# Hybrid block: two gated FFNs around attention, mLSTM and SSD branches

A Trainium2 kernel in Tile, and a series of changes to it. Each change is traced through the code, then its result is given.

The kernel keeps the residual as a [128, 8, 576] tile, runs a gated FFN, a mixer with attention, mLSTM and SSD branches, and a second FFN. Large products use a seven-product Strassen-like scheme over half blocks, each operand split into a high and a low F32R part. `stream` walks the uses of these products: `fetch_sums` and `fetch` load weights into `wx` and `wr` tiles, `operand` splits them into `ph` and `pl` tiles five uses ahead, and TensorE accumulates into the `acc` banks that VectorE and ScalarE evacuate. In the FFN, finished hidden tiles of tag `g` become the `T2` operands through queued jobs, and the last 256 rows of `wout` are multiplied directly. Tile adds all semaphores and hands out each tag's slots in the order of first writes.

## The inputs

The reference program's inputs, by name, type and shape:

~~~text
x_prompt: float32 [1, 512, 1024]
x_sample: float32 [1, 64, 1024]
cache_attn_k: float32 [1, 1, 512, 8, 64]
cache_attn_v: float32 [1, 1, 512, 8, 64]
state_ssd: float32 [1, 1, 16, 64, 128]
state_ssd_conv: float32 [1, 1, 3, 2048]
state_mlstm_c: float32 [1, 1, 4, 128, 128]
state_mlstm_n: float32 [1, 1, 4, 128]
state_mlstm_m: float32 [1, 1, 4]
norm_ffn1: float32 [1, 1024]
w_ffn1_in: float32 [1, 1024, 8192]
w_ffn1_out: float32 [1, 4096, 1024]
norm_mix: float32 [1, 1024]
w_in: float32 [1, 1024, 9752]
ssd_conv_w: float32 [1, 4, 2048]
ssd_conv_b: float32 [1, 2048]
ssd_dt_bias: float32 [1, 16]
ssd_a_log: float32 [1, 16]
ssd_d: float32 [1, 16]
ssd_norm: float32 [1, 1024]
attn_rel_bias: float32 [1, 257, 8]
mlstm_gate_bias: float32 [1, 8]
mlstm_norm: float32 [1, 512]
w_proj_ssd: float32 [1, 1024, 1024]
w_proj_attn: float32 [1, 512, 1024]
w_proj_mlstm: float32 [1, 512, 1024]
w_out: float32 [1, 1024, 1024]
norm_ffn2: float32 [1, 1024]
w_ffn2_in: float32 [1, 1024, 8192]
w_ffn2_out: float32 [1, 4096, 1024]
final_norm: float32 [1024]
~~~

## The kernel

This version passes the check below. Parts that the changes do not touch are left out, as marked.

~~~python
from collections import deque
from contextlib import ExitStack, contextmanager, nullcontext
from functools import partial
import numpy as np
import concourse.bass as bass
import concourse.tile as tile
from concourse import mybir
from concourse.masks import make_identity
F32 = mybir.dt.float32
F32R = mybir.dt.float32r
AF = mybir.ActivationFunctionType
ALU = mybir.AluOpType
AX = mybir.AxisListType
T = 576
TP = 512
HALVES = ((0, 256), (256, 320))
CH = [(0, 128), (128, 128), (256, 128), (384, 128), (512, 64)]
NB = 51
NS = 123
FH = 288
NPLAIN = 4
BUFS = {"g": 9, "t": 5, "P": 4, "Q": 2, "bias": 2}
FBUFS = {"P": 5, "g": 5, "s": 3}
WBUFS = {"wr": 5, "wx": 4, "wy": 2, "ph": 6, "pl": 6}
PBUFS = {"s": 2, "x": 2, "v": 1}
NWARM = 14
AHEAD = 5
EVAC = 300
NGATES = {10: 0, 11: 4}
STAY = (8, 9, 10, 11)
ORDER = [(c[0], int(c[1])) for c in "a0 a1 m0 s0 a2 a3 s1 m1 s2 m2 s3 m3".split()]
TC = {"schedule_with_timeline_sim": True}
C_G1, C_GM, C_GS, C_G2, C_GF = 0, 8, 16, 24, 32
C_D = 40
C_CW = 48
C_CB = 112
C_ML = 128
C_GB = 132
C_AL = 183
C_M0 = 134
C_CS = 135
C_N = 203
O_Z, O_X, O_B, O_C, O_DT = 0, 1024, 2048, 2560, 3072
O_AQ, O_AK, O_AV = 3088, 3600, 4112
O_MQ, O_MK, O_MV, O_MO, O_MI, O_MF = 4624, 5136, 5648, 6160, 6672, 6676
O_GS, O_GA, O_GM = 6680, 7704, 8728
class Rows(list):
    def __getitem__(self, at):
        p, k, t = at
        return super().__getitem__(k)[p, t]
class Hybrid:
    def __init__(self, ctx, tc, I, O):
        self.tc, self.nc, self.I, self.O = tc, tc.nc, I, O
        self.op = None
        self.stay = {}
        self.plan = []
        self.splan = []
        self.ahead = {}
        self.pin = {}
        self.b_i = 0
        self.jobs, self.gap, self.side = deque(), 0, iter(())
        nc = self.nc
        self.const = ctx.enter_context(tc.tile_pool(name="const", bufs=1))
        self.dram = ctx.enter_context(tc.tile_pool(name="scr", bufs=1, space=bass.MemoryType.DRAM))
        c = self.const
        self.R1 = c.tile([128, 8, T], F32, name="R1")
        self.rs = c.tile([128, T], F32, name="rs")
        self.small = ctx.enter_context(tc.tile_pool(name="small", bufs=8, reuse_waits="tile"))
        self.wt = ctx.enter_context(tc.tile_pool(name="wt", bufs=1, reuse_waits="tile"))
        self.xs = self.dram.tile([128, 8, T], F32, name="xs")
        self.ys = [self.dram.tile([128, T], F32, name=f"ys{i}") for i in range(16)]
        self.gs = [self.dram.tile([128, T], F32, name=f"gs{i}") for i in range(24)]
        self.scr = self.dram.tile([24, T], F32, name="scr_rows")
    @contextmanager
    def pools(self, name, **which):
        with ExitStack() as s:
            for n, kw in which.items():
                kw = kw or {}
                setattr(self, n, s.enter_context(self.tc.tile_pool(name=name + n, bufs=1, reuse_waits="tile", **kw)))
            yield
    PS = dict(space=bass.MemoryType.PSUM)
    def operand_tiles(self, pool):
        TG, ops = {}, {}
        for group in ((self.T_X1,), (self.T_X4,), (self.T_X3, self.T_A11), (self.T_A22,), (self.T_A21, self.T_X2)):
            n = len(group)
            hl = [pool.tile([128, n, 4, FH], F32R, name=f"T{p}{n}{group[0]}") for p in "HL"]
            TG[group[0]] = hl
            for i, t in enumerate(group):
                ops[t] = [v[:, i, :, :] for v in hl]
        return TG, ops
    def pair_of(self, pool, shape, names):
        return [pool.tile(shape, F32R, name=n) for n in names]
    @contextmanager
    def ffn_phase(self, name):
        with self.wide(name), self.pools(name, tp=None, wp=None):
            self.mixer = False
            self.TG, self.T = self.operand_tiles(self.tp)
            self.hidden = ExitStack()
            self.hidden_tiles(name)
            yield
            self.hidden.close()
    @contextmanager
    def wide(self, name):
        with self.pools(name, acc=self.PS, psp=self.PS):
            self.pbufs = {"x": 2}
            self.banks, self.bank_i = 6, 0
            yield
    def hidden_tiles(self, name):
        self.hidden.close()
        self.hidden.enter_context(self.pools(name, yp=dict(side="right"), qp=dict(side="right")))
        self.sqp = self.qp, {"na": 1, "sq": 2}
        self.YH, self.YL = self.pair_of(self.yp, [128, 8, T], ("YH", "YL"))
    def t(self, tag, shape=(128, T)):
        pool = self.gp if tag == "g" else self.fp
        return pool.tile(list(shape), F32, name=tag, tag=tag, bufs=BUFS[tag])
    def P(self, shape=(128, T)):
        pool, bufs = (self.fp, BUFS["P"]) if self.mixer else (self.wp, FBUFS["P"])
        return pool.tile(list(shape), F32, name="P", tag="P", bufs=bufs)
    def Q(self, shape=(128, 5, 128)):
        return self.fp.tile(list(shape), F32, name="Q", tag="Q", bufs=BUFS["Q"])
    def unit(self, shape, tag, bufs):
        return self.fp.tile(list(shape), F32, name=tag, tag=tag, bufs=bufs)
    def b(self, step, r0):
        i = 2 + self.b_i % 2 * 3
        self.b_i += 1
        self.nc.scalar.dma_start(self.R1[:, i:i + 2, :], self.rows(r0, 128, step))
        return [self.R1[:, i + j, :] for j in range(3)]
    def bank(self):
        i = self.bank_i % self.banks
        self.bank_i += 1
        return self.acc.tile([128, 512], F32, name="acc", tag=f"acc{i}", bufs=1)
    def half_bank(self, i):
        return self.acc.tile([128, 512], F32, name="acc", tag=f"acc{i}", bufs=1)[:, :FH]
    def ps(self, tag):
        return self.psp.tile([128, 512], F32, name="ps_" + tag, tag=tag, bufs=self.pbufs[tag])
    def squares(self, tag):
        pool, bufs = self.sqp
        if pool is self.op:
            return self.op.tile([128, T], F32, name=bufs[tag], tag=bufs[tag], bufs=2)[:, :320]
        if pool is self.wp:
            o = self.ring("wr") if tag == "na" else pool.tile([128, T], F32, name="g", tag="g", bufs=FBUFS["g"])
            return o[:, :320]
        return pool.tile([128, 320], F32, name=tag, tag=tag, bufs=bufs[tag])
    def sm(self):
        return self.small.tile([128, 8], F32, name="sm", tag="sm")
    def setup(self):
        nc, c = self.nc, self.const
        self.cst = c.tile([128, C_N], F32, name="cst")
        self.ones = c.tile([128, 128], F32, name="ones")
        nc.gpsimd.memset(self.ones, 1.0)
        self.mhalf = c.tile([128, 1], F32, name="mhalf")
# ... lines 152 to 156 left out
        self.ident = c.tile([128, 128], F32, name="ident")
        make_identity(nc, self.ident)
        self.mask = c.tile([128, 128], F32, name="mask")
        nc.gpsimd.affine_select(out=self.mask, in_=self.ones, compare_op=ALU.is_ge, fill=0.0,
                                base=0, pattern=[[1, 128]], channel_multiplier=-1)
        self.zero = c.tile([128, 3], F32, name="zero")
        nc.gpsimd.memset(self.zero, 0.0)
    def weights(self, desc):
        nc = self.nc
        if desc in self.ahead:
            return self.ahead.pop(desc)
        i = len(self.plan)
        self.plan.append(desc)
        out = []
        for c in range(0, 1024, 512):
            w = self.ring("wr")
            nc.sync.dma_start(w, self.I["wblk"][i][:, c:c + 512])
            out.append(self.parts(w))
        return out
    def ring(self, tag, dt=F32, shape=(128, 512)):
        pool = self.gp if tag == "wy" else self.wt
        return pool.tile(list(shape), dt, name=tag, tag=tag, bufs=WBUFS[tag])
    def parts(self, src):
        n = src.shape[1]
        return self.split(src, self.ring("ph", F32R)[:, :n], self.ring("pl", F32R)[:, :n])
    def col(self, name, n0):
        return (name, 0, 1024, n0, 128), [(0, 128, 8)]
    def matmuls(self, ps, h, parts, c0, step, nk, xh, xl, k0):
        nc = self.nc
        a, n = HALVES[h]
# ... lines 187 to 193 left out
    def gemm(self, tiles, xh, xl, k0=0, half_major=False, order=(0, 1)):
# ... lines 195 to 207 left out
        for desc, outs in tiles:
            wt = self.weights(desc)
            for c0, evac in outs:
                for h in range(2):
# ... lines 212 to 214 left out
                    evac(h, ps[:, :n], slice(a, a + n))
    def split(self, src, hi, lo):
        self.nc.scalar.copy(hi, src)
        self.nc.vector.tensor_tensor(lo, src, hi.bitcast(F32), op=ALU.subtract)
        return hi, lo
    def sumsq(self, x, k, h, acc, first=None):
# ... lines 221 to 227 left out
        nc.vector.tensor_tensor(acc[:, :n], acc[:, :n], sq[:, :n], op=ALU.add)
    def rsqrt(self, r, src, m, scale, eps=1e-6):
        nc = self.nc
        first = nc.vector.tensor_scalar(r[:, :m], src, scale, eps, op0=ALU.mult, op1=ALU.add)
        second = nc.gpsimd.tensor_tensor(r[:, :m], r[:, :m], self.mhalf.broadcast_to([128, m]), op=ALU.pow)
        return first.ins, second.ins
    def total(self, sqs, n, pt):
        for c in range((n + 127) // 128):
            L = min(128, n - c * 128)
            for i, sq in enumerate(sqs):
                last = self.nc.tensor.matmul(pt[:L, c:c + 1], sq[:, c * 128:c * 128 + L], self.ones[:, 0:1],
                                             start=(i == 0), stop=(i == len(sqs) - 1))
        return last.ins
    def spread(self, pt, n):
        nc = self.nc
        r = self.sm()
        m = n // 128
        first = self.rsqrt(r, pt[:, :m], m, 1.0 / 1024)
        if n % 128:
            nc.vector.tensor_scalar(r[:64, m:m + 1], pt[:64, m:m + 1], 1.0 / 1024, 1e-6, op0=ALU.mult, op1=ALU.add)
            nc.gpsimd.tensor_tensor(r[:64, m:m + 1], r[:64, m:m + 1], self.mhalf[:64], op=ALU.pow)
        ps = self.ps("x")
        for c in range((n + 127) // 128):
            L = min(128, n - c * 128)
            nc.tensor.matmul(ps[:, c * 128:c * 128 + L], r[:L, c:c + 1].broadcast_to([L, 128]), self.ident[:L, :L],
                             start=True, stop=True)
        return ps, first
    def scaled(self, x, g0, hi, lo, k, sl, tile=False):
        nc = self.nc
        g = self.cst[:, g0 + k:g0 + k + 1]
        x = x if tile else x[:, k, sl]
        nc.scalar.activation(hi[:, k, sl], x, AF.Copy, scale=g)
        nc.vector.scalar_tensor_tensor(lo[:, k, sl], x, g, hi[:, k, sl].bitcast(F32),
                                       op0=ALU.mult, op1=ALU.subtract)
    def norm(self, x, g0, hi, lo):
        nc = self.nc
        with self.tc.high_priority(offset=1500):
            for h, (a, n) in enumerate(HALVES):
# ... lines 266 to 271 left out
                self.total([acc], n, pt)
                nc.scalar.copy(self.rs[:, sl], self.spread(pt, n)[0][:, :n])
    def norm_first(self, x, g0, hi, lo, pin):
        nc, tc = self.nc, self.tc
        after = []
        for h, (a, n) in enumerate(HALVES):
            sl = slice(a, a + n)
            sq = self.s0.tile([128, 8, n], F32, name="sq0", tag=f"sq{h}")
            pt = self.ps("x")
            with ExitStack() as order:
                for i in after:
                    order.enter_context(tc.issue_after(i))
                for k in range(8):
                    self.scaled(x, g0, hi, lo, k, sl)
                    nc.gpsimd.tensor_tensor(sq[:, k, :], x[:, k, sl], x[:, k, sl], op=ALU.mult)
                    if k:
                        nc.vector.tensor_tensor(sq[:, 0, :], sq[:, 0, :], sq[:, k, :], op=ALU.add)
                with tc.high_priority(offset=1500):
                    last = self.total([sq[:, 0, :]], n, pt)
                    if h == 0:
                        self.pin[pin] = last
                    ps, after = self.spread(pt, n)
                    nc.scalar.copy(self.rs[:, sl], ps[:, :n])
    def norm_out(self, x, g0, out):
        nc = self.nc
        with self.tc.high_priority(offset=1500):
            for h in (1, 0):
                a, n = HALVES[h]
                sl = slice(a, a + n)
                acc = self.squares("na")
                pt = self.ps("x")
                for k in range(8):
                    if h == 0 and k == 7:
                        sq = self.squares("sq")
                        nc.scalar.activation(sq[:, :n], x[:, k, sl], AF.Square)
                        self.total([acc, sq], n, pt)
                    else:
                        self.sumsq(x, k, h, acc)
                    nc.scalar.activation(x[:, k, sl], x[:, k, sl], AF.Copy, scale=self.cst[:, g0 + k:g0 + k + 1])
                if h:
                    self.total([acc], n, pt)
                    ps, _ = self.spread(pt, n)
                    rb = self.rs[:, :320]
                    nc.scalar.copy(rb, ps[:, :n])
                else:
                    r = self.sm()
                    self.rsqrt(r, pt[:, :2], 2, 1.0 / 1024)
        tr = [self.bank() for _ in range(4)]
        for k in range(8):
            for c in range(2):
                nc.tensor.transpose(tr[2 * c + k // 4][:, (k % 4) * 128:(k % 4 + 1) * 128],
                                    x[:, k, c * 128:(c + 1) * 128], self.ident)
        for i in range(4):
            o = self.ring("wr")
            if i % 2:
                nc.vector.tensor_scalar(o, tr[i], r[:, i // 2:i // 2 + 1], None, op0=ALU.mult)
            else:
                nc.scalar.activation(o, tr[i], AF.Copy, scale=r[:, i // 2:i // 2 + 1])
            eng = nc.sync if i % 2 else nc.scalar
            eng.dma_start(out[0][i // 2 * 128:(i // 2 + 1) * 128, i % 2 * 512:(i % 2 + 1) * 512], o)
        a, n = HALVES[1]
        sl = slice(a, a + n)
        for k in range(8):
            eng = nc.gpsimd if k % 2 else nc.vector
            eng.tensor_tensor(x[:, k, sl], x[:, k, sl], rb, op=ALU.mult)
            if k % 4 == 3:
                nc.sync.dma_start(out[1].rearrange("(k p) t -> p k t", p=128)[:, k - 3:k + 1, :], x[:, k - 3:k + 1, sl])
    def operands(self, x, g0, kk):
        nc = self.nc
        put = lambda src, t: self.split(src, *(v[:, :, kk, :] for v in self.TG[t]))
        buf = lambda tag: self.op.tile([128, 2, FH], F32, name=tag, tag=tag, bufs=2)
        b1, b2 = buf("xk"), buf("xk")
        for xk, k in ((b1, kk), (b2, kk + 4)):
            nc.vector.scalar_tensor_tensor(xk.rearrange("p h t -> p (h t)"), x[:, k, :],
                                           self.cst[:, g0 + k:g0 + k + 1], self.rs, op0=ALU.mult, op1=ALU.mult)
        put(b1[:, 0:1, :], self.T_X4)
        put(b2[:, 1:2, :], self.T_X1)
        d1 = buf("xd")
        nc.vector.tensor_tensor(d1, b1, b2[:, 1:2, :].broadcast_to([128, 2, FH]), op=ALU.subtract)
        put(d1, self.T_X3)
        d2 = buf("xd")
        nc.vector.tensor_tensor(d2[:, 0, :], b1[:, 1, :], b1[:, 0, :], op=ALU.subtract)
        nc.vector.tensor_tensor(d2[:, 1, :], b2[:, 0, :], b1[:, 0, :], op=ALU.subtract)
        put(d2, self.T_A21)
        d3 = buf("xd")[:, 0:1, :]
        nc.vector.tensor_tensor(d3, b2[:, 1:2, :], b2[:, 0:1, :], op=ALU.subtract)
        put(d3, self.T_A22)
    T_X3, T_A11, T_A21, T_X2, T_A22, T_X4, T_X1 = range(7)
    def fetch_sums(self, desc):
        nc = self.nc
        i = len(self.splan)
        self.splan.append(desc)
        w = desc[4] * 128
        src = self.I["sblk"][i].rearrange("p (q c) -> p q c", q=4)[:, :, :w]
        x12 = self.ring("wx", shape=(128, 2, 512))[:, :, :w]
        nc.sync.dma_start(x12, src[:, 0:2, :])
        return {"x12": x12, "src": src}, lambda: nc.gpsimd.dma_start(x12, src[:, 1:3, :], accum_op=ALU.add)
    def fetch(self, raw):
        for q in (2, 3, 0) if self.mixer else (0, 2, 3):
            raw[q] = self.ring("wr")[:, :raw["src"].shape[2]]
            self.nc.sync.dma_start(raw[q], raw["src"][:, q, :])
    def operand(self, raw, t):
        x12 = raw["x12"]
        add = lambda o, one, two: self.nc.gpsimd.tensor_tensor(o, one, two, op=ALU.add)
        if not self.mixer:
            if t in (self.T_X3, self.T_X4):
                add(x12[:, 0, :], x12[:, 0, :], raw[2 if t == self.T_X3 else 3])
            x3 = x4 = x12[:, 0, :]
        else:
            if t in (self.T_X3, self.T_X4) and "x3" not in raw:
                raw["x3"], raw["x4"] = self.ring("wy"), self.ring("wy")
                add(raw["x3"], x12[:, 0, :], raw[2])
                add(raw["x4"], raw["x3"], raw[3])
            x3, x4 = raw.get("x3"), raw.get("x4")
        return self.parts({self.T_X1: x12[:, 0, :], self.T_X2: x12[:, 1, :], self.T_X3: x3, self.T_X4: x4,
                           self.T_A11: raw[0], self.T_A22: raw[2], self.T_A21: raw[3]}[t])
    def stream(self, seq, order, banks):
        uses = [(n - d, t) for n in range(len(seq) + 1) for d, t in order if 0 <= n - d < len(seq)]
        raw, ops, st, begin = {}, {}, {}, {}
        def make(n, t):
            for m in range(n, min(n + 3, len(seq))):
                if m not in raw:
                    raw[m], begin[m] = self.fetch_sums(seq[m][0])
                if m in begin and (m < n + 2 or t == self.T_X3):
                    begin.pop(m)()
                if m < n + 2 and 0 not in raw[m]:
                    self.fetch(raw[m])
            ops[n, t] = self.operand(raw[n], t)
        for i, (n, t) in enumerate(uses):
            for u in uses[(i + AHEAD if i else 0):i + AHEAD + 1]:
                make(*u)
            _, moving, on = seq[n]
            o = st.setdefault(n, {})
            first = t in (self.T_X1, self.T_X4, self.T_A11)
            if first:
                o[t] = self.half_bank(banks(n)[t])
            ps = o[{self.T_X4: self.T_X4, self.T_A21: self.T_X4, self.T_A11: self.T_A11}.get(t, self.T_X1)]
            self.product(ps, ops.pop((n, t)), moving[t], first)
            with nullcontext() if self.mixer else self.tc.high_priority(offset=EVAC):
                on(t, ps)
            if t == self.T_X2:
                del raw[n], st[n]
    def pairs(self, seq):
        nc = self.nc
        order = ((0, self.T_X1), (0, self.T_A11), (1, self.T_A22), (0, self.T_X4), (0, self.T_X3), (1, self.T_X2),
                 (0, self.T_A21))
        H = (slice(0, FH), slice(FH, T))
        def tmp(ps, scale):
            o = self.gp.tile([128, FH], F32, name="uv", tag="uv", bufs=4)
            with self.tc.high_priority(offset=EVAC):
                nc.scalar.activation(o, ps, AF.Copy, scale=scale)
            return o
        def emit(ps, scale, other=None, op=None):
            def go(dst, a=0, b=FH, func=None):
                with self.tc.high_priority(offset=EVAC):
                    if other is None:
                        nc.scalar.activation(dst, ps[:, a:b], func or AF.Copy, scale=scale)
                        return
                    nc.vector.scalar_tensor_tensor(dst, ps[:, a:b], scale, other[:, a:b], op0=ALU.mult, op1=op)
                if func:
                    nc.scalar.activation(dst, dst, func)
            return go
        def pair(tiles, done):
            ((name, c1), s1, put1), ((_, c2), s2, put2) = tiles
            o = {}
            def on(t, ps):
                if t == self.T_X1:
                    o["v"] = tmp(ps, s1)
                elif t == self.T_X4:
                    o["m6"] = tmp(ps, s2)
                elif t == self.T_A11:
                    put1(1, H[1], emit(ps, s1, o["v"], ALU.add))
                elif t == self.T_X3:
                    o["u"] = tmp(ps, s2)
                elif t == self.T_A21:
                    put2(1, H[1], emit(ps, s2, o["u"], ALU.subtract))
                elif t == self.T_A22:
                    put2(0, H[0], emit(ps, -s2, o["m6"], ALU.add))
                else:
                    put1(0, H[0], emit(ps, s1))
                    if done:
                        done()
            return (name, 0, c1, c2, 4), self.T, on
        self.stream([pair(*p) for p in seq], order, lambda n: {self.T_X1: n % 2, self.T_X4: 2, self.T_A11: 2})
# ... lines 456 to 465 left out
    def drain(self):
        for _ in self.side:
            pass
        for job in self.jobs:
            for _ in job:
                pass
        self.jobs.clear()
    def plain(self, tiles, half_major=False):
        def evac(scale, put):
            def go(h, ps, sl):
                def emit(dst, a=0, b=None, func=None):
                    b = ps.shape[1] if b is None else b
                    self.nc.vector.scalar_tensor_tensor(dst, ps[:, a:b], scale, self.rs[:, sl.start + a:sl.start + b],
                                                        op0=ALU.mult, op1=ALU.mult)
                    if func:
                        self.nc.scalar.activation(dst, dst, func)
                put(h, sl, emit)
            return go
# ... lines 484 to 495 left out
    def swiglu(self, done):
        nc = self.nc
        s = {}
        def on(t, ps):
            if t == self.T_X1:
                s["g"] = self.wp.tile([128, 2, FH], F32, name="g", tag="g", bufs=FBUFS["g"])
                nc.scalar.copy(s["g"][:, 1, :], ps)
            elif t == self.T_A11:
                nc.vector.tensor_tensor(s["g"][:, 1, :], ps, s["g"][:, 1, :], op=ALU.add)
            elif t in (self.T_X3, self.T_X4):
                s[t] = self.P((128, FH))
                nc.scalar.copy(s[t], ps)
            elif t == self.T_A22:
                a = s[self.T_X4]
                nc.vector.tensor_tensor(a, a, ps, op=ALU.subtract)
                nc.scalar.activation(a, a, AF.Silu)
            elif t == self.T_A21:
                a = s[self.T_X3]
                nc.vector.tensor_tensor(a, ps, a, op=ALU.subtract)
                nc.scalar.activation(a, a, AF.Silu)
                nc.gpsimd.tensor_tensor(s["g"][:, 1, :], s["g"][:, 1, :], a, op=ALU.mult)
            else:
                nc.vector.tensor_tensor(s["g"][:, 0, :], ps, s[self.T_X4], op=ALU.mult)
                done(s["g"])
        return on
    def residual(self, x, m, done):
        parts = {self.T_X1: (0, 1, 0.5), self.T_A11: (0, 1, 0.5), self.T_X3: (1, 1, -0.5), self.T_X4: (1, 0, 0.5),
                 self.T_A22: (1, 0, -0.5), self.T_A21: (1, 1, 0.5), self.T_X2: (0, 0, 0.5)}
        def on(t, ps):
            e, h, scale = parts[t]
            o = x[:, 2 * m + e, h * FH:(h + 1) * FH]
            self.nc.vector.scalar_tensor_tensor(o, ps, scale, o, op0=ALU.mult, op1=ALU.add)
            if t == self.T_X2 and done:
                done()
        return on
    def hidden_operands(self, kk, b1, b2):
        nc = self.nc
        put = lambda src, t: self.split(src, *(v[:, kk, :] for v in self.T2[t]))
        sub = lambda o, one, two: nc.vector.tensor_tensor(o, one, two, op=ALU.subtract)
        (b11, b12), (b21, b22) = ((b[:, 0, :], b[:, 1, :]) for b in (b1, b2))
        put(b22, self.T_X1)
        yield 1
        for t, b in ((self.T_A11, b12), (self.T_X3, b11)):
            d = self.P((128, FH))
            sub(d, b, b22)
            put(d, t)
            yield 1
        put(b11, self.T_X4)
        yield 1
        for t, one, two in ((self.T_A22, b22, b21), (self.T_A21, b12, b11), (self.T_X2, b21, b11)):
            sub(one, one, two)
            put(one, t)
            yield 1
    def rest(self, k, h):
        return [v[:, 3, :] for v in self.T2[(self.T_X1, self.T_A11, self.T_X4, self.T_A22)[2 * k + h]]]
    def hidden_parts(self, k, g):
        for h in range(2):
            self.split(g[:, h, :], *self.rest(k, h))
            yield 1
    def ffn(self, x, g0, win, wout, name, last=(0, 1)):
        nc = self.nc
        rs = self.rs
        def evac_a(box):
            def go(h, ps, sl):
                s = self.op.tile([128, 320], F32, name="s", tag="s", bufs=FBUFS["s"])
                n = ps.shape[1]
                nc.vector.tensor_tensor(s[:, :n], ps, rs[:, sl], op=ALU.mult)
                nc.scalar.activation(s[:, :n], s[:, :n], AF.Silu)
                nc.gpsimd.tensor_tensor(s[:, :n], s[:, :n], rs[:, sl], op=ALU.mult)
                box[h] = s
            return go
        def evac_b(box):
            def go(h, ps, sl):
                n = ps.shape[1]
                if h == 0:
                    box["g"] = self.wp.tile([128, 2, FH], F32, name="g", tag="g", bufs=FBUFS["g"])
                g = box["g"].rearrange("p h t -> p (h t)")
                nc.vector.tensor_tensor(g[:, sl], ps, box[h][:, :n], op=ALU.mult)
            return go
        def evac_o(ot):
            def go(h, ps, sl):
                nc.vector.scalar_tensor_tensor(x[:, ot, sl], ps, 0.5, x[:, ot, sl], op0=ALU.mult, op1=ALU.add)
            return go
        def at(c, j):
            return (8 * c + (j if c == 3 and j > 5 else j % 2 * (3 if c == 3 else 4) + j // 2)) * 128
        boxes = [{} for _ in range(NPLAIN)]
        tiles = []
        for j, box in enumerate(boxes):
            tiles.append(((win, 0, 1024, at(0, j), 128), [(0, evac_a(box))]))
            tiles.append(((win, 0, 1024, 4096 + at(0, j), 128), [(0, evac_b(box))]))
        with self.pools(name, op=None):
            self.gemm(tiles[:3], self.YH, self.YL, half_major=True)
# ... lines 588 to 591 left out
        def second_tiles():
            self.hidden.close()
            self.hidden.enter_context(self.pools(name, yp=dict(side="right")))
            _, self.T2 = self.operand_tiles(self.yp)
        second_tiles()
        got, free = {}, [True]
        def flush():
            if not free[0]:
                return
            for c, j in sorted(got):
                if c == 3 and j > 5:
                    self.jobs.append(self.hidden_parts(j - 6, got.pop((c, j))))
                elif j % 2 == 0 and (c, j + 1) in got:
                    self.jobs.append(self.hidden_operands(j // 2, got.pop((c, j)), got.pop((c, j + 1))))
                    if j == 6:
                        free[0] = False
        def unit(c, j):
            def done(g):
                got[c, j] = g
                flush()
            return (win, 0, 4096 + at(c, j), at(c, j), 4), self.T, self.swiglu(done)
        def out(c, m):
            def done():
                free[0] = True
                flush()
            return ((wout, 1024 * c, 256 * m, 256 * m + 128, 3 if c == 3 else 4), self.T2,
                    self.residual(x, m, done if m == 3 else None))
        for j, box in enumerate(boxes):
            got[0, j] = box["g"]
        flush()
        seq = [unit(0, j) for j in range(NPLAIN, 8)]
        for c in range(1, 4):
            seq += [unit(c, j) for j in range(2)] + [out(c - 1, m) for m in range(4)] + [unit(c, j) for j in range(2, 8)]
        seq += [out(3, m) for m in range(4)]
        order = ((0, self.T_X1), (1, self.T_A22), (0, self.T_A11), (1, self.T_A21), (0, self.T_X3), (1, self.T_X2),
                 (0, self.T_X4))
        self.stream(seq, order, lambda n: {self.T_X1: n % 3, self.T_A11: 3, self.T_X4: 4 + n % 2})
        self.drain()
        wt = {}
        for n, halves in [(n, (0, 1)) for n in range(6)] + [(n, (h,)) for h in last for n in (6, 7)]:
            m = n // 4
            if m not in wt:
                wt[m] = self.weights((wout, 3840, 256, m * 512, 512))
            for h in halves:
                ps = self.bank()[:, :FH]
                for k, (hi, lo) in enumerate(wt[m]):
                    th, tl = self.rest(k, h)
                    wsl = slice(n % 4 * 128, n % 4 * 128 + 128)
                    for i, (w, t) in enumerate(((hi, th), (hi, tl), (lo, th))):
                        nc.tensor.matmul(ps, w[:, wsl], t, start=(k == 0 and i == 0), stop=(k == 1 and i == 2))
                evac_o(n)(h, ps, slice(h * FH, (h + 1) * FH))
        self.sqp = self.wp, None
    def gates(self, pre):
        nc, TM = self.nc, self.TM
        view = lambda i, w: self.R1[:, i, 0:5 * w].rearrange("p (c w) -> p c w", w=w)
        X, u, d, p, q = view(1, 24), view(2, 20), view(3, 20), view(4, 20), view(5, 20)
        nc.gpsimd.memset(X[64:128, 4, :], 0.0)
        ps = self.ps("x")
        for c, (a, n) in enumerate(CH):
            nc.tensor.transpose(ps[:n, c * 24:(c + 1) * 24], pre[0:24, a:a + n], self.ident[0:24, 0:24])
# ... lines 652 to 654 left out
        S = X[:, :, 0:20]
# ... lines 656 to 694 left out
        ms = self.small.tile([128, 8], F32, name="ms", tag="ms", bufs=1)
# ... lines 696 to 711 left out
        mo = self.small.tile([128, 2], F32, name="mo", tag="mo", bufs=1)
# ... lines 713 to 723 left out
    def rows(self, r0, n, step=0):
        return bass.AP(self.scr.tensor, self.scr.offset + r0 * T, [[0, n]] + [[step * T, 2]] * bool(step) + [[1, T]])
    def attn_gemm(self, i):
        nc = self.nc
        out, count = {}, {}
        def put(then):
            def go(h, sl, emit):
                if then not in out:
                    out[then] = self.t("g")
                emit(out[then][:, sl])
                count[then] = count.get(then, 0) + 1
                if count[then] == 2 and then != "q":
                    nc.sync.dma_start(self.O[then][i * 128:(i + 1) * 128, :], out[then])
            return go
        tiles = [(("w_in", O_AQ + i * 128), 0.125, put("q")),
                 (("w_in", O_AK + i * 128), 1.0, put("k")), (("w_in", O_AV + i * 128), 1.0, put("v"))]
        return tiles, out
    def tok_major(self, src, dst, c0=0, s0=512):
        nc = self.nc
        ps = self.ps("x")
# ... lines 744 to 751 left out
    def attn(self, i, t):
        nc = self.nc
        q, kT, vT = t["q"], t["k"], t["v"]
        H = (slice(0, 64), slice(64, 128))
# ... lines 756 to 772 left out
        def scaled(P, nk, total):
            r = self.sm()
            nc.vector.reciprocal(r[:, 0:1], total)
            nc.scalar.activation(P[:, :nk], P[:, :nk], AF.Copy, scale=r[:, 0:1])
        def turned(P, nk):
            PT = self.Q()
            for k0 in range(0, nk, 512):
                pt = self.ps("x")
                n = min(512, nk - k0)
                L = min(n, 128)
# ... lines 783 to 824 left out
        for c in range(4):
            PT = [turned(P, 128 * (c + 1)) for P in Ps]
# ... lines 827 to 835 left out
        PT = turned(Ps[0], 576)
# ... lines 837 to 848 left out
        def put(key, func=None):
            def go(hf, sl, emit):
                if key not in out:
                    out[key] = self.t("g")
                emit(out[key][:, sl], func=func)
            return go
# ... lines 855 to 858 left out
    def ml(self, h, t):
# ... lines 860 to 872 left out
        D = self.P()
# ... lines 874 to 895 left out
        C = None
        for c, (a, n) in enumerate(CH):
            if c == 4:
                C = C0
# ... lines 900 to 914 left out
            C = C2
# ... lines 916 to 978 left out
        def zed(j, col):
            return ("w_in", col), 1.0, lambda h, sl, emit: emit(self.R1[:, j, sl])
# ... lines 981 to 984 left out
    def ssd(self, g, t):
# ... lines 986 to 1013 left out
        for j in range(2):
# ... lines 1015 to 1078 left out
            D = self.cst[:, C_D + 2 * g + j:C_D + 2 * g + j + 1]
# ... lines 1080 to 1096 left out
            R = self.R1[:, j, :]
# ... lines 1098 to 1130 left out
    def merge(self):
        nc, tc = self.nc, self.tc
        def rows():
            return [Rows(self.mp.tile([128, T], F32R, name=f"Y{v}", tag=f"{v}{i}", bufs=1) for i in range(8)) for v in "HL"]
        ys = [self.mp.tile([128, T], F32, name="y", tag="y", bufs=4) for _ in range(4)]
        YH, YL = rows()
        merged = self.mp.tile([128, 8, T], F32, name="merged")
        ZH, ZL = [Rows(self.xp.tile([128, T], F32R, name=f"Z{v}{i}") for i in range(8)) for v in "HL"]
        def load(src, eng=nc.gpsimd):
            y = ys.pop() if ys else self.mp.tile([128, T], F32, name="y", tag="y", bufs=4)
            eng.dma_start(y, src)
            return y
# ... lines 1143 to 1153 left out
        def put(n, branch):
# ... lines 1155 to 1165 left out
            return go
        def heads(*which, eng=nc.gpsimd):
            for i in which:
                y = load(self.ys[i], eng)
                if i < 4:
                    self.split(y, YH[:, i, :], YL[:, i, :])
                else:
                    self.scaled(y, C_ML - 4, YH, YL, i, slice(0, T), tile=True)
        def half(branch, which):
            w = ("w_proj_attn", "w_proj_mlstm")[branch - 1]
            for m in which:
                self.gemm([((w, 0, 512, m * 256, 256), [(e * 128, put(2 * m + e, branch)) for e in range(2)])],
                          YH, YL, k0=4 * branch - 4)
        def ssd(which):
            for k in which:
                y = load(self.ys[8 + k])
                nc.vector.scalar_tensor_tensor(y, y, self.cst[:, C_GS + k:C_GS + k + 1], self.rs,
                                               op0=ALU.mult, op1=ALU.mult)
                self.split(y, ZH[:, k, :], ZL[:, k, :])
# ... lines 1185 to 1203 left out
        XH, XL = rows()
# ... lines 1205 to 1208 left out
        def res(n):
            def go(h, ps, sl):
                nc.vector.scalar_tensor_tensor(self.R1[:, n, sl], ps, 0.5, self.R1[:, n, sl], op0=ALU.mult, op1=ALU.add)
            return go
# ... lines 1213 to 1216 left out
    def run(self):
# ... lines 1218 to 1240 left out
        with self.pools("m", gp=dict(side="right")):
            with self.pools("m", tp=None):
                self.TG, self.T = self.operand_tiles(self.tp)
                self.co = self.gp.tile([128, 16, 6], F32, name="co")
                self.TM = self.gp.tile([128, 5, 128], F32, name="TM")
# ... lines 1246 to 1254 left out
    def branches(self, x):
# ... lines 1256 to 1269 left out
            def put_gate(h, sl, emit):
                emit(pre[:, sl])
                nc.vector.tensor_scalar(pre[:, sl], pre[:, sl], self.cst[:, C_GB:C_GB + 1], None, op0=ALU.add)
            self.plain([(("gate", 0), 1.0, put_gate)])
        with self.pools("m", acc=self.PS, psp=self.PS, fp=None):
            self.pbufs = PBUFS
            self.sqp = self.fp, {"sq": 2}
            na = self.fp.tile([128, T], F32, name="sumsq")
            self.ss = [na[:, a:a + n] for a, n in HALVES]
            def queue(n):
                self.jobs.append(units[ORDER[n][0]][1](ORDER[n][1], got[ORDER[n]][1]))
                if n == len(ORDER) - 1:
                    self.jobs.append(self.ssd_norm())
            queue(0)
            queue(1)
            self.side = self.gates(pre)
            seq = []
            gates = iter((0, 1, 2, 3, 8, 9, 10, 11, 6, 7, 4, 5))
            for n in range(2, len(ORDER)):
                for u in ORDER[n:n + 2]:
                    if u not in got:
                        got[u] = units[u[0]][0](u[1])
                tiles = got[ORDER[n]][0]
                if len(tiles) % 2:
                    tiles = tiles + [got[ORDER[n + 1]][0].pop()]
                seq += [(tiles[j:j + 2], None) for j in range(0, len(tiles), 2)]
                seq[-1] = (seq[-1][0], partial(queue, n))
                seq += [(self.merge_gates(next(gates)), None) for _ in range(NGATES.get(n, 1))]
            self.pairs(seq)
            self.drain()
_INS = {"xT": (1024, T), "wblk": (NB, 128, 1024), "sblk": (NS, 128, 2048), "cst": (128, C_N), "bias": (128, 8, 256), "ckT": (512, 512),
        "cv": (512, 512), "s0": (128, 1024), "mc0": (4, 128, 129)}
_OUTS = {"y0": (256, 1024), "y1": (1024, T - 256), "k": (512, T), "v": (512, T), "s": (2, 128, 1024), "co": (128, 16, 6),
         "c": (2, 4, 128, 129), "m": (4, 2)}
def build(tc, I, O):
    with ExitStack() as ctx:
        k = Hybrid(ctx, tc, I, O)
        k.run()
    return k.plan, k.splan
def pack(plans, inp):
    plan, splan = plans
    a = {k: np.asarray(v) for k, v in inp.items()}
    f32 = np.float32
# ... lines 1313 to 1315 left out
                              "w_ffn2_in", "w_ffn2_out")}
    gate = np.zeros((1024, 128), f32)
    gate[:, 0:16] = w["w_in"][:, O_DT:O_DT + 16]
    gate[:, 16:20] = w["w_in"][:, O_MF:O_MF + 4]
    gate[:, 20:24] = w["w_in"][:, O_MI:O_MI + 4]
    w["gate"] = gate
    wb = np.empty((NB, 128, 1024), f32)
    for i, (n, r0, nr, c0, ncol) in enumerate(plan):
        blk = w[n][r0:r0 + nr, c0:c0 + ncol]
        wb[i] = blk.reshape(nr // 128, 128, ncol).transpose(1, 0, 2).reshape(128, 1024)
    out["wblk"] = wb
    sb = np.zeros((NS, 128, 4, 4, 128), f32)
    for i, (n, r0, c1, c2, nk) in enumerate(splan):
        r1 = r0 + nk * 128
        for q, (c, r) in enumerate(((c1, r0), (c1, r1), (c2, r1), (c2, r0))):
            sb[i, :, q, :nk] = w[n][r:r + nk * 128, c:c + 128].reshape(nk, 128, 128).transpose(1, 0, 2)
    out["sblk"] = sb.reshape(NS, 128, 2048)
    cst = np.zeros((128, C_N), f32)
    for c, n in ((C_G1, "norm_ffn1"), (C_GM, "norm_mix"), (C_GS, "ssd_norm"), (C_G2, "norm_ffn2")):
        cst[:, c:c + 8] = a[n][0].reshape(8, 128).T
    cst[:, C_GF:C_GF + 8] = a["final_norm"].reshape(8, 128).T
    cst[:, C_D:C_D + 8] = np.repeat(a["ssd_d"][0], 64).reshape(8, 128).T
    cst[:, C_CW:C_CW + 64] = a["ssd_conv_w"][0].reshape(4, 16, 128).transpose(2, 1, 0).reshape(128, 64)
    cst[:, C_CB:C_CB + 16] = a["ssd_conv_b"][0].reshape(16, 128).T
    cst[:, C_ML:C_ML + 4] = a["mlstm_norm"][0].reshape(4, 128).T
    cst[0:16, C_GB] = a["ssd_dt_bias"][0]
    cst[16:20, C_GB] = a["mlstm_gate_bias"][0, 4:]
    cst[20:24, C_GB] = a["mlstm_gate_bias"][0, :4]
    cst[:, C_AL:C_AL + 16] = a["ssd_a_log"][0]
    cst[0:4, C_M0] = a["state_mlstm_m"][0, 0]
    cst[:, C_CS:C_CS + 48] = a["state_ssd_conv"][0, 0].reshape(3, 16, 128).transpose(2, 1, 0).reshape(128, 48)
    out["cst"] = cst
    idx = np.minimum(np.arange(128)[:, None] - np.arange(256)[None, :] + 256, 256)
    tab = a["attn_rel_bias"][0]
    out["bias"] = np.ascontiguousarray(tab[idx.clip(0)].transpose(0, 2, 1))
    out["ckT"] = np.ascontiguousarray(a["cache_attn_k"][0, 0].reshape(512, 512).T)
    out["cv"] = np.ascontiguousarray(a["cache_attn_v"][0, 0].reshape(512, 512))
    out["s0"] = np.ascontiguousarray(a["state_ssd"][0, 0].reshape(1024, 128).T)
    out["mc0"] = np.ascontiguousarray(np.concatenate([a["state_mlstm_c"][0, 0], a["state_mlstm_n"][0, 0][:, :, None]], axis=2))
    return out
def unpack(r):
    y1, k, v = (np.ascontiguousarray(r[n].T) for n in ("y1", "k", "v"))
    y = np.concatenate([r["y0"], y1], axis=0)
    res = [y[:TP].reshape(1, TP, 1024), y[TP:].reshape(1, 64, 1024)]
    for i, sl in enumerate((slice(0, TP), slice(TP, T))):
        n = sl.stop - sl.start
        res += [k[sl].reshape(1, 1, n, 8, 64), v[sl].reshape(1, 1, n, 8, 64),
                r["s"][i].T.reshape(1, 1, 16, 64, 128),
                r["co"][:, :, 3 * i:3 * i + 3].transpose(2, 1, 0).reshape(1, 1, 3, 2048),
                r["c"][i, :, :, :128].reshape(1, 1, 4, 128, 128), r["c"][i, :, :, 128].reshape(1, 1, 4, 128),
                r["m"][:, i].reshape(1, 1, 4)]
    return tuple(np.ascontiguousarray(x) for x in res)
def kernel(**inputs):
# ... lines 1369 to 1371 left out
    I = {k: nc.dram_tensor("in_" + k, s, F32, kind="ExternalInput").ap() for k, s in _INS.items()}
    O = {k: nc.dram_tensor("out_" + k, s, F32, kind="ExternalOutput").ap() for k, s in _OUTS.items()}
# ... lines 1374 to 1379 left out
~~~

## The check

Each version is built for the chip and then run in the instruction-level simulator with its race detector on. The run must end, and the outputs must be finite and agree with the reference within bounds. A version can fail by a data race (a PSUM bank conflict among them), a semaphore race, a deadlock, NaN or inf, wrong values, a read of memory that it has not written, or a refusal by the build. The simulator fills memory that was never written with NaN and refuses most reads of bytes that still belong to an earlier tile. Tile gives a tile its slot at its first write; tiles of one tag take their slots in the order in which the code first writes them, while other ready work may be reordered; a deadlock over slots is found when the kernel is built.

## Change 1, to the kernel above

~~~diff
--- before.py
+++ after.py
@@ -361,14 +361,13 @@
         nc = self.nc
         i = len(self.splan)
         self.splan.append(desc)
-        w = desc[4] * 128
-        src = self.I["sblk"][i].rearrange("p (q c) -> p q c", q=4)[:, :, :w]
-        x12 = self.ring("wx", shape=(128, 2, 512))[:, :, :w]
+        src = self.I["sblk"][i].rearrange("p (q c) -> p q c", q=4)
+        x12 = self.ring("wx", shape=(128, 2, 512))
         nc.sync.dma_start(x12, src[:, 0:2, :])
         return {"x12": x12, "src": src}, lambda: nc.gpsimd.dma_start(x12, src[:, 1:3, :], accum_op=ALU.add)
     def fetch(self, raw):
         for q in (2, 3, 0) if self.mixer else (0, 2, 3):
-            raw[q] = self.ring("wr")[:, :raw["src"].shape[2]]
+            raw[q] = self.ring("wr")
             self.nc.sync.dma_start(raw[q], raw["src"][:, q, :])
     def operand(self, raw, t):
         x12 = raw["x12"]
~~~

The change drops the width `w` from `fetch_sums` and `fetch`, so every `x12` and `wr` tile is loaded and split at the full 512 columns, also where `desc[4]` is 3. Two things are to be checked: whether the fourth block of such an `sblk` entry holds only zeros, and whether `moving[t]` at index 3 holds written, finite values whenever a product reads it.

`pack` starts from `sb = np.zeros((NS, 128, 4, 4, 128), f32)` and fills `sb[i, :, q, :nk]`. In the printed code only `out(3, m)` passes 3, so there columns 384 to 511 of all four `q` stay 0.0; every other printed entry has `desc[4]` 4, where `w` was 512 already. The accumulating DMA adds 0 to 0, the `add` in `operand` keeps 0, and `split` gives hi 0 and lo 0 - 0. The ring tiles were already 512 wide per `q`, so no slot grows and every loaded byte is written.

`operand_tiles` gives each operand four blocks, so index 3 exists. The pair with `j == 6` runs `hidden_operands(3, ...)`, which writes index 3 of all seven `T2` operands for chunks 0 to 2, and `out(0, m)` already multiplies that index with nonzero weights. In chunk 3 `hidden_parts` rewrites it for `T_X1`, `T_A11`, `T_X4` and `T_A22`. On whichever side of that write Tile orders a product, it reads finite values. Zero weights times finite values add 0, so the sums are those of three blocks.

Verdict: it passes the check.

Result: the version passed the check.

## Change 2, to the kernel above

This one passes the check and is taken as given; later changes start from it.

~~~diff
--- before.py
+++ after.py
@@ -58,6 +58,7 @@
         self.ahead = {}
         self.pin = {}
         self.b_i = 0
+        self.then = None
         self.jobs, self.gap, self.side = deque(), 0, iter(())
         nc = self.nc
         self.const = ctx.enter_context(tc.tile_pool(name="const", bufs=1))
@@ -310,9 +311,7 @@
                     nc.scalar.activation(x[:, k, sl], x[:, k, sl], AF.Copy, scale=self.cst[:, g0 + k:g0 + k + 1])
                 if h:
                     self.total([acc], n, pt)
-                    ps, _ = self.spread(pt, n)
-                    rb = self.rs[:, :320]
-                    nc.scalar.copy(rb, ps[:, :n])
+                    rb = self.spread(pt, n)[0][:, :n]
                 else:
                     r = self.sm()
                     self.rsqrt(r, pt[:, :2], 2, 1.0 / 1024)
@@ -332,8 +331,7 @@
         a, n = HALVES[1]
         sl = slice(a, a + n)
         for k in range(8):
-            eng = nc.gpsimd if k % 2 else nc.vector
-            eng.tensor_tensor(x[:, k, sl], x[:, k, sl], rb, op=ALU.mult)
+            nc.vector.tensor_tensor(x[:, k, sl], x[:, k, sl], rb, op=ALU.mult)
             if k % 4 == 3:
                 nc.sync.dma_start(out[1].rearrange("(k p) t -> p k t", p=128)[:, k - 3:k + 1, :], x[:, k - 3:k + 1, sl])
     def operands(self, x, g0, kk):
@@ -411,6 +409,8 @@
                 on(t, ps)
             if t == self.T_X2:
                 del raw[n], st[n]
+            if self.then:
+                self.then = self.then()
     def pairs(self, seq):
         nc = self.nc
         order = ((0, self.T_X1), (0, self.T_A11), (1, self.T_A22), (0, self.T_X4), (0, self.T_X3), (1, self.T_X2),
@@ -601,7 +601,15 @@
             for c, j in sorted(got):
                 if c == 3 and j > 5:
                     self.jobs.append(self.hidden_parts(j - 6, got.pop((c, j))))
+                    for m in (2 * j - 12, 2 * j - 11):
+                        w = self.wp.tile([128, T], F32, name="g", tag="g", bufs=FBUFS["g"])[:, :512]
+                        if m % 2 == 0:
+                            self.plan.append((wout, 3840, 256, m * 256, 512))
+                        nc.sync.dma_start(w, self.I["wblk"][len(self.plan) - 1][:, m % 2 * 512:m % 2 * 512 + 512])
+                        raws.append(w)
                 elif j % 2 == 0 and (c, j + 1) in got:
+                    if c == 3:
+                        self.jobs.append(iter((2,)))
                     self.jobs.append(self.hidden_operands(j // 2, got.pop((c, j)), got.pop((c, j + 1))))
                     if j == 6:
                         free[0] = False
@@ -610,36 +618,38 @@
                 got[c, j] = g
                 flush()
             return (win, 0, 4096 + at(c, j), at(c, j), 4), self.T, self.swiglu(done)
-        def out(c, m):
+        raws = []
+        def rest(m, n):
+            hi, lo = self.parts(raws.pop(0))
+            banks = deque((n % 3, (n + 2) % 3, 3, 4 + n % 2))
+            for e, h in ((0, 0), (0, 1), (1, 0), (1, 1)) if m < 3 else [(e, h) for h in last for e in range(2)]:
+                ps = self.half_bank(banks.pop())
+                for k in range(2):
+                    th, tl = self.rest(k, h)
+                    wsl = slice(k * 256 + e * 128, k * 256 + e * 128 + 128)
+                    for i, (w, t) in enumerate(((hi, th), (hi, tl), (lo, th))):
+                        nc.tensor.matmul(ps, w[:, wsl], t, start=(k == 0 and i == 0), stop=(k == 1 and i == 2))
+                evac_o(2 * m + e)(h, ps, slice(h * FH, (h + 1) * FH))
+        def out(c, m, n=None):
             def done():
+                if c == 3:
+                    self.then = partial(rest, m, n)
+                    return
                 free[0] = True
                 flush()
             return ((wout, 1024 * c, 256 * m, 256 * m + 128, 3 if c == 3 else 4), self.T2,
-                    self.residual(x, m, done if m == 3 else None))
+                    self.residual(x, m, done if m == 3 or c == 3 else None))
         for j, box in enumerate(boxes):
             got[0, j] = box["g"]
         flush()
         seq = [unit(0, j) for j in range(NPLAIN, 8)]
         for c in range(1, 4):
             seq += [unit(c, j) for j in range(2)] + [out(c - 1, m) for m in range(4)] + [unit(c, j) for j in range(2, 8)]
-        seq += [out(3, m) for m in range(4)]
+        seq += [out(3, m, len(seq) + m) for m in range(4)]
         order = ((0, self.T_X1), (1, self.T_A22), (0, self.T_A11), (1, self.T_A21), (0, self.T_X3), (1, self.T_X2),
                  (0, self.T_X4))
         self.stream(seq, order, lambda n: {self.T_X1: n % 3, self.T_A11: 3, self.T_X4: 4 + n % 2})
         self.drain()
-        wt = {}
-        for n, halves in [(n, (0, 1)) for n in range(6)] + [(n, (h,)) for h in last for n in (6, 7)]:
-            m = n // 4
-            if m not in wt:
-                wt[m] = self.weights((wout, 3840, 256, m * 512, 512))
-            for h in halves:
-                ps = self.bank()[:, :FH]
-                for k, (hi, lo) in enumerate(wt[m]):
-                    th, tl = self.rest(k, h)
-                    wsl = slice(n % 4 * 128, n % 4 * 128 + 128)
-                    for i, (w, t) in enumerate(((hi, th), (hi, tl), (lo, th))):
-                        nc.tensor.matmul(ps, w[:, wsl], t, start=(k == 0 and i == 0), stop=(k == 1 and i == 2))
-                evac_o(n)(h, ps, slice(h * FH, (h + 1) * FH))
         self.sqp = self.wp, None
     def gates(self, pre):
         nc, TM = self.nc, self.TM
@@ -1322,6 +1332,9 @@
     wb = np.empty((NB, 128, 1024), f32)
     for i, (n, r0, nr, c0, ncol) in enumerate(plan):
         blk = w[n][r0:r0 + nr, c0:c0 + ncol]
+        if nr == 256:
+            wb[i] = blk.reshape(2, 128, 2, 256).transpose(1, 2, 0, 3).reshape(128, 1024)
+            continue
         wb[i] = blk.reshape(nr // 128, 128, ncol).transpose(1, 0, 2).reshape(128, 1024)
     out["wblk"] = wb
     sb = np.zeros((NS, 128, 4, 4, 128), f32)
~~~

## Change 3, on top of change 2

~~~diff
--- before.py
+++ after.py
@@ -601,12 +601,6 @@
             for c, j in sorted(got):
                 if c == 3 and j > 5:
                     self.jobs.append(self.hidden_parts(j - 6, got.pop((c, j))))
-                    for m in (2 * j - 12, 2 * j - 11):
-                        w = self.wp.tile([128, T], F32, name="g", tag="g", bufs=FBUFS["g"])[:, :512]
-                        if m % 2 == 0:
-                            self.plan.append((wout, 3840, 256, m * 256, 512))
-                        nc.sync.dma_start(w, self.I["wblk"][len(self.plan) - 1][:, m % 2 * 512:m % 2 * 512 + 512])
-                        raws.append(w)
                 elif j % 2 == 0 and (c, j + 1) in got:
                     if c == 3:
                         self.jobs.append(iter((2,)))
@@ -618,9 +612,13 @@
                 got[c, j] = g
                 flush()
             return (win, 0, 4096 + at(c, j), at(c, j), 4), self.T, self.swiglu(done)
-        raws = []
         def rest(m, n):
-            hi, lo = self.parts(raws.pop(0))
+            w = self.ring("wr")
+            if m % 2 == 0:
+                self.tail = len(self.plan)
+                self.plan.append((wout, 3840, 256, m * 256, 512))
+            nc.sync.dma_start(w, self.I["wblk"][self.tail][:, m % 2 * 512:m % 2 * 512 + 512])
+            hi, lo = self.parts(w)
             banks = deque((n % 3, (n + 2) % 3, 3, 4 + n % 2))
             for e, h in ((0, 0), (0, 1), (1, 0), (1, 1)) if m < 3 else [(e, h) for h in last for e in range(2)]:
                 ps = self.half_bank(banks.pop())
~~~

The change loads the weights of `rest` inside `rest`, into a `wr` tile, instead of ahead of time into `g` tiles in `flush`. Two things are to be checked: whether `self.tail` names the `wblk` entry that holds the columns for each `m`, and whether a `wr` slot comes free for `w` without an operand split that is ordered behind it in `ph` and `pl`.

`rest(0)` and `rest(2)` set `self.tail` to the entry they append, with 512 columns from 0 and from 512; `rest(1)` and `rest(3)` reuse it at `m % 2 * 512`. `pack` lays 256-row blocks out in those two halves, so each `m` finds its columns.

Let use i be `T_X2` of `out(3, 0)`. With `AHEAD` 5, `make` has run up to i + 5, `T_A21` of `out(3, 1)`; its call for `T_X1` of `out(3, 2)`, use i + 2, already ran `fetch` for `out(3, 3)`. Five `wr` tiles still await readers: `raw[2]` and `raw[3]` of `out(3, 2)`, split at i + 10 and i + 12, and three of `out(3, 3)`, first split at i + 11. `WBUFS["wr"]` is 5.

So `w` waits for the split at i + 10. That split first writes `ph` and `pl` tiles that the code places behind those of `self.parts(w)`, which need `w` loaded. The circle is closed. The `T_X2` splits of `out(3, 1)` to `out(3, 3)` stand behind it too, holding three of four `wx` slots. The build finds a deadlock.

Verdict: it deadlocks.

Result: the version deadlocked.

~~~text
DeadlockException: Deadlock detected!
Tile wx_8039 (needed by I-8040, InstDMACopy from kernel.py::365) is waiting for a slot of tag 'wx' (without tag= or offset=, a tile's tag is its name) of pool 'wt' (bufs=4); all of that tag's slots are held by wx_6449, wx_6590, wx_6746, wx_8030.
Tile wr_6929 (needed by I-6930, InstDMACopy from kernel.py::620) is waiting for a slot of tag 'wr' (without tag= or offset=, a tile's tag is its name) of pool 'wt' (bufs=5); all of that tag's slots are held by wr_6742, wr_6744, wr_6866, wr_6868, wr_6870.
If the tiles on a line above must be live at the same time, raise bufs= for their tag or give some of them another tag.
  line 1385, in kernel: with tile.TileContext(nc, **TC) as tc:
~~~

## Change 4, on top of change 2

~~~diff
--- before.py
+++ after.py
@@ -58,7 +58,6 @@
         self.ahead = {}
         self.pin = {}
         self.b_i = 0
-        self.then = None
         self.jobs, self.gap, self.side = deque(), 0, iter(())
         nc = self.nc
         self.const = ctx.enter_context(tc.tile_pool(name="const", bufs=1))
@@ -409,8 +408,6 @@
                 on(t, ps)
             if t == self.T_X2:
                 del raw[n], st[n]
-            if self.then:
-                self.then = self.then()
     def pairs(self, seq):
         nc = self.nc
         order = ((0, self.T_X1), (0, self.T_A11), (1, self.T_A22), (0, self.T_X4), (0, self.T_X3), (1, self.T_X2),
@@ -599,17 +596,11 @@
             if not free[0]:
                 return
             for c, j in sorted(got):
+                if c == 3:
+                    self.jobs.append(iter((2,)))
                 if c == 3 and j > 5:
                     self.jobs.append(self.hidden_parts(j - 6, got.pop((c, j))))
-                    for m in (2 * j - 12, 2 * j - 11):
-                        w = self.wp.tile([128, T], F32, name="g", tag="g", bufs=FBUFS["g"])[:, :512]
-                        if m % 2 == 0:
-                            self.plan.append((wout, 3840, 256, m * 256, 512))
-                        nc.sync.dma_start(w, self.I["wblk"][len(self.plan) - 1][:, m % 2 * 512:m % 2 * 512 + 512])
-                        raws.append(w)
                 elif j % 2 == 0 and (c, j + 1) in got:
-                    if c == 3:
-                        self.jobs.append(iter((2,)))
                     self.jobs.append(self.hidden_operands(j // 2, got.pop((c, j)), got.pop((c, j + 1))))
                     if j == 6:
                         free[0] = False
@@ -618,9 +609,13 @@
                 got[c, j] = g
                 flush()
             return (win, 0, 4096 + at(c, j), at(c, j), 4), self.T, self.swiglu(done)
-        raws = []
         def rest(m, n):
-            hi, lo = self.parts(raws.pop(0))
+            w = self.ring("wr")
+            if m % 2 == 0:
+                self.tail = len(self.plan)
+                self.plan.append((wout, 3840, 256, m * 256, 512))
+            nc.sync.dma_start(w, self.I["wblk"][self.tail][:, m % 2 * 512:m % 2 * 512 + 512])
+            hi, lo = self.parts(w)
             banks = deque((n % 3, (n + 2) % 3, 3, 4 + n % 2))
             for e, h in ((0, 0), (0, 1), (1, 0), (1, 1)) if m < 3 else [(e, h) for h in last for e in range(2)]:
                 ps = self.half_bank(banks.pop())
@@ -633,7 +628,7 @@
         def out(c, m, n=None):
             def done():
                 if c == 3:
-                    self.then = partial(rest, m, n)
+                    rest(m, n)
                     return
                 free[0] = True
                 flush()
~~~

The change calls `rest` directly from `done`, loads its weights there into a `wr` tile, and queues an `iter((2,))` job for every `c == 3` entry that `flush` visits. Two things are to be checked: whether `w` can get a `wr` slot without work ordered behind `rest`, and whether `hidden_operands` and `hidden_parts` are emitted before the products that read their `T2` tiles.

`done` runs inside `on(t, ps)` at `T_X2`, use i, of `out(3, 0)`. The same iteration of `stream` has already made use i + 5. The made uses include `T_X1` of `out(3, 2)`, whose `make` fetched `out(3, 3)`. Of the `wr` tiles so far, `out(3, 2)` still holds `raw[2]` and `raw[3]`, last read by splits i + 10 and i + 12, and `out(3, 3)` holds three, the first read at i + 11. That is all 5 slots when `rest(0)` asks for `w`.

The earliest release is the `T_A22` split at i + 10. Its `ph` tile comes later in the code than the one `self.parts(w)` writes, and `high_priority` does not change the order of first writes within a tag. The split waits for that `ph` tile, the tile for `w`, and `w` for the split: a deadlock at build.

`flush` visits `c == 3` entries ten times, so ten `iter((2,))` jobs replace three. The queued jobs write `T2` and `P` tiles and, in place, `g` tiles, and take no `wr`, `ph` or `pl` slot. Their timing cannot open the circle, and no value is computed.

Verdict: it deadlocks.

Result: the version deadlocked.

~~~text
DeadlockException: Deadlock detected!
Tile wx_8039 (needed by I-8040, InstDMACopy from kernel.py::364) is waiting for a slot of tag 'wx' (without tag= or offset=, a tile's tag is its name) of pool 'wt' (bufs=4); all of that tag's slots are held by wx_6449, wx_6590, wx_6744, wx_8030.
Tile wr_6929 (needed by I-6930, InstDMACopy from kernel.py::617) is waiting for a slot of tag 'wr' (without tag= or offset=, a tile's tag is its name) of pool 'wt' (bufs=5); all of that tag's slots are held by wr_6740, wr_6742, wr_6862, wr_6864, wr_6866.
If the tiles on a line above must be live at the same time, raise bufs= for their tag or give some of them another tag.
  line 1382, in kernel: with tile.TileContext(nc, **TC) as tc:
~~~
